# A change to a kernel

A Trainium2 kernel in raw Bass. Each change is traced through the code before it is run; then its result is given, and at the end why.

## The inputs

From the reference program:

~~~python
D_MODEL = 1024
BATCH = 1
SEQ = 1024
DEPTH = 1
GLA_HEADS = 4
GLA_DK = 128
GLA_DV = 256
GLA_GATE_RANK = 16
GLA_TAU = 16.0
GLA_CHUNK = 64
MLA_HEADS = 8
MLA_Q_RANK = 384
MLA_KV_RANK = 256
MLA_NOPE = 128
MLA_ROPE = 64
MLA_V = 128
ROPE_THETA = 10000.0
ATTN_BLOCK = 128
D_FF = 2816
CONV_WIDTH = 3
DN_ALPHA = (2.0 * DEPTH) ** 0.25
DN_BETA = (8.0 * DEPTH) ** -0.25
LN_EPS = 1e-5
RMS_EPS = 1e-6
IN_SPLITS = (
    GLA_HEADS * GLA_DK,
    GLA_HEADS * GLA_DK,
    GLA_HEADS * GLA_DV,
    GLA_GATE_RANK,
    GLA_HEADS * GLA_DV,
    MLA_Q_RANK,
    MLA_KV_RANK,
    MLA_ROPE,
    D_MODEL,
    D_MODEL,
)
D_IN = sum(IN_SPLITS)
kernel_name = "hybrid_gla_mla_convffn_deepnorm"
_drawn_inputs = setup_inputs
def setup_inputs(seed: int = 0) -> dict:
    key = jax.random.key(seed)
    ks = jax.random.split(key, 24)
    f32 = jnp.float32
    L = DEPTH
    def w(k, shape, fan_in, scale=1.0):
        return jax.random.normal(k, shape, f32) * (scale * fan_in ** -0.5)
    def gain(k, shape):
        return 1.0 + 0.02 * jax.random.normal(k, shape, f32)
    def bias(k, shape):
        return 0.02 * jax.random.normal(k, shape, f32)
    x = jax.random.normal(ks[0], (BATCH, SEQ, D_MODEL), f32)
    offs = jax.random.randint(ks[1], (BATCH, 1), 0, 4096, dtype=jnp.int32)
    positions = (offs + jnp.arange(SEQ, dtype=jnp.int32)[None, :]).astype(jnp.int32)
    return {
        "x": x,
        "positions": positions,
        "w_in": w(ks[2], (L, D_MODEL, D_IN), D_MODEL),
        "gla_w_gate_up": w(ks[3], (L, GLA_GATE_RANK, GLA_HEADS * GLA_DK), GLA_GATE_RANK),
        "gla_b_gate": bias(ks[4], (L, GLA_HEADS * GLA_DK)),
        "gla_norm_g": gain(ks[5], (L, GLA_DV)),
        "w_gla_o": w(ks[6], (L, GLA_HEADS * GLA_DV, D_MODEL), GLA_HEADS * GLA_DV),
        "mla_q_norm_g": gain(ks[7], (L, MLA_Q_RANK)),
        "mla_w_uq": w(ks[8], (L, MLA_Q_RANK, MLA_HEADS * (MLA_NOPE + MLA_ROPE)), MLA_Q_RANK),
        "mla_kv_norm_g": gain(ks[9], (L, MLA_KV_RANK)),
        "mla_w_ukv": w(ks[10], (L, MLA_KV_RANK, MLA_HEADS * (MLA_NOPE + MLA_V)), MLA_KV_RANK),
        "w_mla_o": w(ks[11], (L, MLA_HEADS * MLA_V, D_MODEL), MLA_HEADS * MLA_V),
        "w_out": w(ks[12], (L, D_MODEL, D_MODEL), D_MODEL, DN_BETA),
        "ln1_g": gain(ks[13], (L, D_MODEL)),
        "ln1_b": bias(ks[14], (L, D_MODEL)),
        "w_up": w(ks[15], (L, D_MODEL, 2 * D_FF), D_MODEL),
        "conv_w": w(ks[16], (L, CONV_WIDTH, 2 * D_FF), CONV_WIDTH),
        "conv_b": bias(ks[17], (L, 2 * D_FF)),
        "w_down": w(ks[18], (L, D_FF, D_MODEL), D_FF, DN_BETA),
        "ln2_g": gain(ks[19], (L, D_MODEL)),
        "ln2_b": bias(ks[20], (L, D_MODEL)),
    }
def setup_inputs(seed=0):
    import zlib
    import numpy as np
    out = dict(_drawn_inputs(seed))
    spreads = {}
    factors = {'gla_w_gate_up': 3.326,
     'gla_b_gate': 21.68,
     'gla_norm_g': 43.037,
     'mla_q_norm_g': 8.0,
     'mla_kv_norm_g': 8.0,
     'ln1_b': 2.749,
     'conv_b': 6.995,
     'ln2_g': 8.036,
     'ln2_b': 8.359}
    for name, (base, spread) in spreads.items():
        noise = np.random.default_rng([zlib.crc32(name.encode()), seed]).standard_normal(out[name].shape)
        drawn = base * np.exp(spread * noise) if base else spread * noise
        out[name] = __import__('jax').numpy.asarray(drawn.astype(out[name].dtype))
    for name, factor in factors.items():
        out[name] = (out[name] * factor).astype(out[name].dtype)
    return out
~~~

## The kernel

This version passes the check below. Parts that the changes do not touch are left out, as marked.

~~~python
from contextlib import ExitStack
import concourse.bass as bass
from concourse import mybir
F32 = mybir.dt.float32
F32R = mybir.dt.float32r
I32 = mybir.dt.int32
ALU = mybir.AluOpType
ACT = mybir.ActivationFunctionType
AX = mybir.AxisListType.X
P = 128
HALF = 512
D, S = 1024, 1024
KT, TT = D // P, S // P
GH, DK, DV, RANK, TAU, CHUNK = 4, 128, 256, 16, 16.0, 64
MH, QR, KR, NOPE, ROPE, MV = 8, 384, 256, 128, 64, 128
# ... lines 16 to 25 left out
C_V = C_K + GH * DK
C_R = C_V + GH * DV
C_OG = C_R + RANK
C_CQ = C_OG + GH * DV
C_KR = C_CQ + QR + KR
# ... lines 31 to 36 left out
class Chain:
    def __init__(self, eng, sem):
        self.eng, self.sem, self.n = eng, sem, 0
    def done(self, ins):
        ins.then_inc(self.sem, 1)
        self.n += 1
        return self.n
    def wait(self, value=None):
        self.eng.wait_ge(self.sem, self.n if value is None else value)
def block_kernel(nc, x, positions, w_in, gla_w_gate_up, gla_b_gate, gla_norm_g, w_gla_o, mla_q_norm_g,
# ... lines 47 to 49 left out
    with ctx:
# ... lines 51 to 79 left out
        ident = creg("ident", [P, P])
        mask_gla = creg("mask_gla", [P, P])
        zero_col = creg("zero_col", [P, 1])
        b_gate = creg("b_gate", [P, GH])
        norm_g = creg("norm_g", [P, 2])
        lat_g = creg("lat_g", [P, QKT + KVT])
        small = creg("small", [P, 64])
        eps_rms = creg("eps_rms", [P, 1])
        QK = KT // 2
        areg = Region(A0, 64 * KB)
        xT_hi = areg("xT_hi", [P, KT, S], F32R)
        xT_lo = areg("xT_lo", [P, KT, S], F32R)
        xT_raw = nc.alloc_sbuf_tensor_at("xT_raw", [P, KT, S], F32, offset=A0 + 32 * KB)
        def put(name, shape, kb, dt=F32, home=R0):
            return nc.alloc_sbuf_tensor_at(name, list(shape), dt, offset=home + kb * KB)
# ... lines 95 to 99 left out
        xs1 = [put(f"xs1_{u}", (P, HALF), 64 + 2 * u) for u in range(2)]
        xs2 = [put(f"xs2_{u}", (P, HALF), 68 + 2 * u) for u in range(2)]
        xp1 = [put(f"xp1_{u}", (P, HALF), 72 + 2 * u) for u in range(2)]
        xp5 = [put(f"xp5_{u}", (P, HALF), 76 + 2 * u) for u in range(2)]
# ... lines 104 to 117 stand in the diff
        oT_st = [put(f"oT_st{i}", (P, HALF), 80 + 2 * i) for i in range(2)]
        r = Region(R0 + 84 * KB, 4 * KB)
        state = r("state", [P, DV])
        att = [r(f"att{i}", [P, P]) for i in range(2)]
        kst = [r(f"kst{i}", [P, P]) for i in range(2)]
        sq_junk = r("sq_junk", [P, DV])
        ss = [small[:, 0:8], small[:, 16:24]]
        rs = [small[:, 8:16], small[:, 24:32]]
# ... lines 126 to 130 left out
        pos_i = creg("pos_i", [P, TT], I32)
        ifreq = creg("ifreq", [P, HR])
        lat_fm = [put(f"lat_fm{c}", (P, S), 64 + 4 * c if c < 4 else 44) for c in range(QKT + KVT)]
        sqq, sqk = put("sqq", (P, S), 48), put("sqk", (P, S), 52)
# ... lines 135 to 140 stand in the diff
        kab_st = [put("ka_st", (P, S), 8, F32R), put("kb_st", (P, S), 80, F32R)]
        d_og = dram("d_og", [GH * DV, S])
        d_ogs = dram("d_ogs", [GH * DV, S])
# ... lines 144 to 168 left out
        qr_rot = [r(f"qr_rot{i}", [P, MH, ROPE]) for i in range(2)]
# ... lines 170 to 255 left out
        win = w_in[0].rearrange("(k p) c -> p k c", p=P)
        def wbuf(n):
            return n % 2 if n < down0 else (n + 1) % 2
        def raw_at(n):
            return w_raw[wbuf(n)] if n else rk_raw
        def raw(n, k, c):
            return raw_at(n)[:, 0:k * c].rearrange("p (k c) -> p k c", k=k)
# ... lines 263 to 270 stand in the diff
            slot(("v", h), KT, DV, (0, DV, win[:, :, C_V + h * DV:C_V + (h + 1) * DV]))
        wglo = w_gla_o[0].rearrange("(k p) c -> p k c", p=P)
        for i in range(4):
            slot(("gl", i), 4, HALF, (0, HALF, wglo[:, 4 * (i // 2):4 * (i // 2) + 4, i % 2 * HALF:(i % 2 + 1) * HALF]))
        uq = mla_w_uq[0].rearrange("(k p) (h c) -> p k h c", p=P, c=NOPE + ROPE)
        ukv = mla_w_ukv[0].rearrange("(k p) (h c) -> p k h c", p=P, c=NOPE + MV)
        slot(("rope", 0), QKT, MH * ROPE, *[(h * ROPE, ROPE, uq[:, :, h, NOPE:]) for h in range(MH)])
        slot(("vall", 0), KVT, MH * MV, *[(h * MV, MV, ukv[:, :, h, NOPE:]) for h in range(MH)])
        for h in range(MH):
            slots.append((("mla", h), QKT + KVT, P, (("q", uq[:, :, h, 0:NOPE]), ("k", ukv[:, :, h, 0:NOPE]))))
        for j in range(4):
            slot(("mlao", j), KT, 256, (0, 256, w_mla_o[0].rearrange("(k p) c -> p k c", p=P)[:, :, j * 256:(j + 1) * 256]))
        wout = w_out[0].rearrange("(k p) c -> p k c", p=P)
        WOUT = [(th, dh, part) for th in range(2) for dh in range(2) for part in ((1, 0) if th and dh else (0, 1))]
        for j, (th, dh, part) in enumerate(WOUT):
            slot(("wout", j), 4, HALF, (0, HALF, wout[:, 4 * part:4 * part + 4, dh * HALF:(dh + 1) * HALF]))
# ... lines 287 to 289 left out
        NEAR, FAR = slice(0, HALF), slice(HALF, D)
# ... lines 291 to 301 left out
        XPAIRS = 7
        XPRODUCTS = 14 * XPAIRS
        XTILES = [C_GA + i * P for i in range(8)] + [C_GB + i * P for i in range(8)]
        XTILES += [C_OG + i * P for i in range(8)] + [C_CQ + i * P for i in range(4)]
        X_BANK = (0, 4, 1, 5, 2, 6, 3, 7)
# ... lines 307 to 324 left out
        PAIRS = FT // 2
        PRODUCTS = 14 * PAIRS
# ... lines 327 to 352 left out
        consts = sem("consts")
        tile_in = [sem(f"tile_in{t}") for t in range(TT)]
        par_landed = sem("par_landed")
        xt_done = sem("xt_done")
        mm = sem("mm")
        ev_a = sem("ev_a")
# ... lines 359 to 371 left out
        for half in range(2):
            group(("gate", 0, half), "a")
        for half in range(2):
# ... lines 375 to 380 left out
        for h in range(GH):
            for t in range(TT):
# ... lines 383 to 388 left out
                if h < GH - 1:
# ... lines 390 to 411 left out
        for ev in groups:
            cnt[ev] += 1
            ev_at.append(({"a": ev_a, "v": ev_v}[ev], cnt[ev]))
        def bank_no(g):
            return g % 4 if g < first8 else (g - first8) % 8
# ... lines 417 to 427 stand in the diff
        sig_st = [sem("sig_st0"), sem("sig_st1")]
        ld_in = [sem("ld_in0"), sem("ld_in1")]
        ga_in = [sem("ga_in0"), sem("ga_in1")]
# ... lines 431 to 464 left out
        MO_ORDER = (2, 0, 1) + tuple(range(3, 16))
# ... lines 466 to 589 left out
        def _(sp):
# ... lines 591 to 595 left out
            def slot_load(n):
                name, k, c, parts = slots[n]
                if name[0] == "mla":
                    at = 0
                    for what, src in parts:
                        kk = QKT if what == "q" else KVT
                        dst = w_raw[wbuf(n)][:, at * P:(at + kk) * P].rearrange("p (k c) -> p k c", k=kk)
                        sp.dma_start(dst, src).then_inc(w_landed[wbuf(n)], 16)
                        at += kk
                else:
                    for c0, cc, src in parts:
                        sp.dma_start(raw(n, k, c)[:, :, c0:c0 + cc], src).then_inc(w_landed[wbuf(n)], 16)
            def x_load(m, u, second):
                at = w_raw[u][:, second * 2 * HALF:(second + 1) * 2 * HALF].rearrange("p (k c) -> p k c", k=KT)
                c0 = XTILES[2 * (2 * m + u) + second]
                sp.dma_start(at, win[:, :, c0:c0 + P]).then_inc((upv_in if second else upg_in)[u], 16)
            def parameters(part):
                if part == 0:
# ... lines 614 to 620 stand in the diff
                        sp.dma_start(b_gate[:, :], gla_b_gate[0].rearrange("(j p) -> p j", p=P)).then_inc(par_landed, 16)
                        sp.dma_start(norm_g[:, :], gla_norm_g[0].rearrange("(j p) -> p j", p=P)).then_inc(par_landed, 16)
                    if part == 2:
                        sp.dma_start(lat_g[:, 0:QKT], mla_q_norm_g[0].rearrange("(j p) -> p j", p=P)).then_inc(par_landed, 16)
                        sp.dma_start(ln_cols[:, 0, :], ln1_g[0].rearrange("(j p) -> p j", p=P)).then_inc(par_landed, 16)
                        sp.dma_start(ln_cols[:, 1, :], ln1_b[0].rearrange("(j p) -> p j", p=P)).then_inc(par_landed, 16)
                        sp.dma_start(lat_g[:, QKT:], mla_kv_norm_g[0].rearrange("(j p) -> p j", p=P)).then_inc(par_landed, 16)
# ... lines 628 to 648 left out
            sp.wait_ge(sm["up_mm"], XPRODUCTS - 8)
            slot_load(0)
            sp.wait_ge(sm["up_w"], XPRODUCTS)
            for n in range(1, down0):
# ... lines 653 to 669 left out
                if slots[n][0] == ("gl", 3):
                    sp.wait_ge(sm["ms_io"], 48)
                    sp.wait_ge(lat_out, 16)
                    sp.wait_ge(sm["ou_mm"], GH * TT)
# ... lines 674 to 694 left out
            def f_store(m):
                last = m == PAIRS - 1
                for what, src, landed, made in (("A11", up_g[0][0], f_out[0], 3 if last else 1), ("A22", up_g[1][1], f_rest, 2 if last else 4),
                                                ("A12", up_g[1][0], f_out[1], 4)):
                    sp.wait_ge(sm["f_ok"], 4 * m + made)
                    sp.dma_start(d_f[DN.index(what), m], src[:, :]).then_inc(landed, 16)
                sp.wait_ge(sm["f_sums"], m + 1)
                for what, src, landed in (("S1", f_sum[0], s_out), ("S3", up_g[0][1], f_rest), ("S2", f_sum[1], s_out), ("S4", f_sum[2], s_out)):
                    sp.dma_start(d_f[DN.index(what), m], src[:, :]).then_inc(landed, 16)
# ... lines 704 to 721 left out
            def h_loads(m):
                j0 = 2 * m - 2
                half = j0 // TT
                if j0 % TT == 0:
# ... lines 726 to 730 left out
                    for src, dst in ((ln1_g, h_g), (ln1_b, h_b)):
                        sp.dma_start(dst[:, :], src[0].partition_broadcast(P)[:, half * HALF:(half + 1) * HALF]).then_inc(hg_in, 16)
# ... lines 733 to 747 left out
            for t in range(TT):
                sp.wait_ge(sm["ln_n"], t + 1)
                sp.dma_start(d_h[t * P:(t + 1) * P, :], h_tok[:, t, :]).then_inc((h_near if t < 4 else h_far)[0], 16)
            for m in range(PAIRS):
                if m + 1 < PAIRS:
                    for u in range(2):
                        sp.wait_ge(*s_made(m, "S3", u))
                        sp.wait_ge(sm["up_w"], XPRODUCTS + place(m, "S4", u) + 1)
# ... lines 756 to 760 left out
                if m + 1 < PAIRS:
                    for u in range(2):
                        sp.wait_ge(sm["up_w"], XPRODUCTS + 14 * m + 13 + u)
# ... lines 764 to 767 left out
            sp.wait_ge(sm["up_mm"], XPRODUCTS + place(PAIRS - 1, "A12", 1) + 1)
# ... lines 769 to 775 left out
            sp.wait_ge(sm["up_mm"], XPRODUCTS + place(PAIRS - 1, "S1", 1) + 1)
# ... lines 777 to 779 left out
            sp.wait_ge(sm["up_mm"], XPRODUCTS + place(PAIRS - 1, "S2", 1) + 1)
# ... lines 781 to 783 left out
            sp.wait_ge(sm["up_mm"], XPRODUCTS + place(PAIRS - 1, "S3", 1) + 1)
# ... lines 785 to 788 left out
            sp.wait_ge(sm["up_mm"], DN0)
# ... lines 790 to 811 left out
            sp.wait_ge(sm["ln2_end"], 2)
            sp.dma_start(out[0, 7 * P:8 * P, HALF:D], z[7][:, HALF:D]).then_inc(sm["out_stored"], 16)
        @block.gpsimd
        def _(pool):
            ms = Chain(pool, consts)
            ms.done(nc.gpsimd.memset(zero_col[:, :], 0.0))
            ms.done(nc.gpsimd.memset(ident[:, :], 1.0))
            ms.done(nc.gpsimd.memset(mask_gla[:, :], 1.0))
            ms.wait()
            ms.done(nc.gpsimd.affine_select(ident[:, :], ident[:, :], pattern=[[-1, P]], compare_op=ALU.is_equal,
                                            fill=0.0, base=0, channel_multiplier=1))
            ms.done(nc.gpsimd.affine_select(mask_gla[:, :], mask_gla[:, :], pattern=[[1, P]], compare_op=ALU.is_ge,
                                            fill=0.0, base=0, channel_multiplier=-1))
            ms.wait()
            ms.done(nc.gpsimd.memset(mask_gla[0:CHUNK, CHUNK:P], 0.0))
            ms.done(nc.gpsimd.memset(ones64[:, :], 1.0))
# ... lines 828 to 833 stand in the diff
                nc.gpsimd.tensor_tensor(x_ring(g, True), x_operand(g), x_ring(g).bitcast(F32), ALU.subtract).then_inc(sm["up_w"], 1)
            def x_sum(dst, a, b, op):
                nc.gpsimd.tensor_tensor(dst, a, b, op).then_inc(sm["s_ok"], 1)
            def x_s1(m, u):
# ... lines 838 to 877 left out
            def split_part(n, part, parts):
                name, k, c, _ = slots[n]
                step = k * c // parts
                w = slice(part * step, (part + 1) * step)
                b = wbuf(n)
                src = raw_at(n)
                if part == 0:
                    pool.wait_ge(w_landed[b], landed_value[n])
                    if n >= down0 and n < down0 + 2:
                        pool.wait_ge(sm["up_mm"], XPRODUCTS + (PRODUCTS - 4 if n == down0 else PRODUCTS))
                    elif n >= 2:
# ... lines 889 to 894 stand in the diff
                if part == parts - 1:
                    low.then_inc(w_split, 1)
                else:
                    wc.done(low)
            def rope_low(t):
                pool.wait_ge(sm["qr_hi"], t + 1)
                nc.gpsimd.tensor_tensor(qr_hl[t % 3][:, :, ROPE:2 * ROPE].bitcast(F32R), qr_rot[t % 2][:, :, :],
                                        qr_hl[t % 3][:, :, 0:ROPE], ALU.subtract).then_inc(sm["rot_ok"], 1)
# ... lines 903 to 928 left out
            ms.wait()
# ... lines 930 to 947 left out
            def up_low(g):
                pool.wait_ge(sm["up_hi"], XPRODUCTS + g + 1)
                nc.gpsimd.tensor_tensor(ring(g, True), operand(g), ring(g).bitcast(F32), ALU.subtract).then_inc(sm["up_w"], 1)
# ... lines 951 to 955 left out
            def s24_sums(m, u):
# ... lines 957 to 959 left out
                pool.wait_ge(sm["up_w"], XPRODUCTS + place(m, "A12", u) + 1)
                w_sum(s4_sb[u], w_raw[u][:, HALF:2 * HALF], s2_sb[u][:, :], ALU.subtract)
            def s3_sum(m, u):
                pool.wait_ge(sm["up_w"], XPRODUCTS + place(m, "S1", u) + 1)
# ... lines 964 to 994 left out
        def _(pe):
# ... lines 996 to 999 left out
            def split3(out_ap, terms, start=True, stop=True, more=False):
                for i, (ah, al, bh, bl) in enumerate(terms):
                    pe.matmul(out_ap, ah, bh, start=start and i == 0, stop=False, skip_group_check=more)
                    pe.matmul(out_ap, ah, bl, start=False, stop=False, skip_group_check=more)
                    last = pe.matmul(out_ap, al, bh, start=False, stop=stop and i == len(terms) - 1, skip_group_check=more)
                return last
# ... lines 1006 to 1009 left out
            def feature_group(kind, name, c0, c, half):
                n = need(name)
                free(kind)
                hs = slice(half * HALF, (half + 1) * HALF)
                split3(bank(kind)[0:c, :], [(w_part(n, k, c0, c), w_part(n, k, c0, c, True), xT_hi[:, k, hs], xT_lo[:, k, hs])
                                            for k in range(KT)]).then_inc(mm, 1)
            def qk_group(h, j):
                feature_group(("qk", h, j), ("qk", h), j // 2 * P, P, j % 2)
            def v_group(h, j):
                n = need(("v", h))
                kind = ("v", h, j)
                free(kind)
                for i in range(2):
                    t = 2 * j + i
                    last = split3(bank(kind)[:, i * DV:(i + 1) * DV],
                                  [(xT_hi[:, k, t * P:(t + 1) * P], xT_lo[:, k, t * P:(t + 1) * P],
                                    w_part(n, k, 0, DV), w_part(n, k, 0, DV, True)) for k in range(KT)])
                last.then_inc(mm, 1)
            def transposes(kind, srcs):
                free(kind)
                for i, s_ap in enumerate(srcs):
                    last = pe.transpose(bank(kind)[:, i * P:(i + 1) * P], s_ap, ident[:, :])
                last.then_inc(mm, 1)
            def gates(h):
# ... lines 1034 to 1040 stand in the diff
                if i >= 1:
                    pe.wait_ge(sm["att_ok"], i)
                    pe.wait_ge(sm["kst_ok"], i)
                c = slice(t * P, (t + 1) * P)
# ... lines 1045 to 1047 left out
                pe.transpose(psum[7][:, 0:P], k[:, t, 1:3, :], ident[:, :]).then_inc(sm["att_mm"], 1)
# ... lines 1049 to 1061 left out
            pe.wait_ge(consts, 5)
            for t in range(4):
                pe.wait_ge(tile_in[t], 16)
                for k in range(KT):
                    last = pe.transpose(psum[X_BANK[k]][:, t * P:(t + 1) * P], x_tok[t][:, k * P:(k + 1) * P], ident[:, :])
                    if t == 3:
                        last.then_inc(xt_done, 1)
            def x_rows_t(k, bk):
                for j in range(4):
                    last = pe.transpose(psum[bk][:, j * P:(j + 1) * P], x_tok[4 + j][:, k * P:(k + 1) * P], ident[:, :])
                last.then_inc(xt_done, 1)
            UP_BANK = {"A11": 0, "A12": 0, "S1": 1, "S4": 1, "S2": 3, "S3": 2, "A22": 2}
            def x_product(m, what, u, js=range(QK)):
# ... lines 1075 to 1077 left out
                last = split3(up_bank(u, UP_BANK[what]),
                              [(wh[:, j * P:(j + 1) * P], wl[:, j * P:(j + 1) * P], *x_moving(what, j)) for j in js],
                              start=what in ("A11", "S1", "S2", "S3") and js[0] == 0, stop=js[-1] == QK - 1, more=what in ("A12", "S4", "A22"))
                if js[-1] == QK - 1:
                    last.then_inc(sm["up_mm"], 1)
            pe.wait_ge(*xd("lo", 3))
            for u in range(2):
                pe.wait_ge(*xa("raw", u))
                x_product(0, "A11", u)
            pe.wait_ge(*xd("raw", 3))
# ... lines 1088 to 1091 left out
            pe.wait_ge(*xa("raw", 5))
            pe.wait_ge(*xd("raw", 7))
# ... lines 1094 to 1106 left out
            for m in range(XPAIRS):
                for what in order(m):
                    for u in range(2):
# ... lines 1110 to 1125 left out
                        if what == "A22":
                            if m == 0:
                                pe.wait_ge(*xd("t4_lo", QK - 1))
                            pe.wait_ge(*xu_made(m, "c22", u))
# ... lines 1130 to 1155 stand in the diff
            for j in range(4):
                kind = ("ls", j)
                free(kind)
                pe.matmul(bank(kind)[0:1, :], ones_m[:, 0:1], (sqq, sqk)[j // 2][:, j % 2 * HALF:(j % 2 + 1) * HALF], start=True, stop=True).then_inc(mm, 1)
# ... lines 1160 to 1162 left out
            for j in range(4):
                m, half = divmod(j, 2)
                c0 = 0 if m else ROPE
# ... lines 1166 to 1169 left out
            def gla_o(out_ap, part, f, half, ks, start=True, stop=True):
                n = need(("gl", 2 * part + f // 4))
                hs = slice(half * HALF, (half + 1) * HALF)
                c0 = f % 4 * P
                return split3(out_ap, [(w_part(n, k, c0, P), w_part(n, k, c0, P, True), oT_hi[:, 4 * part + k, hs], oT_lo[:, 4 * part + k, hs])
                                       for k in ks], start=start, stop=stop)
            for h in range(GH):
                pe.wait_ge(sm["prep_done"], h + 1)
                for t in range(TT):
                    att_part(h, t)
                    if h < GH - 1 and t == 0:
# ... lines 1181 to 1190 left out
                    else:
                        for i in (2 * t, 2 * t + 1):
# ... lines 1193 to 1196 left out
                            gla_o(bank(("gp", i)), 0, f, half, range(4)).then_inc(mm, 1)
                    out_part(h, t)
            def o3_transposes(half):
                pe.wait_ge(sm["o_scaled"], GH + half)
                for vt in range(2):
                    if half:
                        pe.wait_ge(sm["o3_ev"], vt + 1)
                    for i in range(4):
                        last = pe.transpose(psum[6 + vt][:, i * P:(i + 1) * P], o_tok[1][:, 4 * half + i, vt * P:(vt + 1) * P], ident[:, :])
                    last.then_inc(sm["o3_mm"], 1)
            pe.wait_ge(sm["op_lo"], 8)
            for i in range(6):
                free(("go", i))
                if i == 4:
                    pe.wait_ge(sm["att_ok"], GH * TT)
                if i == 5:
                    pe.wait_ge(sm["o_ev"], GH * TT)
                gla_o(bank(("go", i)), 1, i // 2, i % 2, (0, 1), stop=False)
                if i == 3:
                    pe.wait_ge(sm["st_ev"], GH * TT)
                    pe.wait_ge(sm["kst_ok"], GH * TT)
                    o3_transposes(0)
            o3_transposes(1)
            for i in range(16):
                pe.wait_ge(sm["op_lo"], 12 if i % 2 else 10)
                if i < 6:
                    gla_o(bank(("go", i)), 1, i // 2, i % 2, (2, 3), start=False).then_inc(mm, 1)
# ... lines 1224 to 1227 left out
                gla_o(bank(("go", i)), 1, i // 2, i % 2, range(4)).then_inc(mm, 1)
            def project_terms(h, j):
                n = need(("mla", h))
                half, kts, k0 = j % 2, (QKT, KVT)[j // 2], (0, QKT)[j // 2]
                hs = slice(half * HALF, (half + 1) * HALF)
# ... lines 1233 to 1253 left out
            for t in range(TT + 2):
# ... lines 1255 to 1261 left out
                else:
                    for j in (2 * (t - TT), 2 * (t - TT) + 1):
                        free(("p0", j))
                        split3(bank(("p0", j)), project_terms(0, j)).then_inc(mm, 1)
# ... lines 1266 to 1271 left out
            def scores(s):
# ... lines 1273 to 1284 left out
                for c0 in range(0, w, HALF):
# ... lines 1286 to 1291 left out
                    last = pe.matmul(o, qrA[h % 2][:, q], kB[:, c], start=False, stop=True)
                last.then_inc(sm["s_mm"], 1)
            def probs_t(s):
                h, qb = block_at(s)
                pe.wait_ge(sm["p_norm"], s + 1)
                for g in range(1 if qb < 4 else 2):
# ... lines 1298 to 1300 left out
                    for kb in range(4 * g, min(qb + 1, 4 * g + 4)):
                        last = pe.transpose(psum[4 + tg % 2][:, (kb - 4 * g) * P:(kb - 4 * g + 1) * P],
                                            p_sb[s % 3][:, kb * P:(kb + 1) * P], ident[:, :])
                    last.then_inc(sm["t_mm"], 1)
            def values(s):
# ... lines 1306 to 1314 left out
                for kb in range(4 * sb + 4):
# ... lines 1316 to 1318 left out
                    last = pe.matmul(psum[6][:, c], vl[:, kb, :], pT_hi[:, kb, c], start=False, stop=kb == 4 * sb + 3)
                last.then_inc(sm["pv_mm"], 1)
            def mo_terms(g, ks):
                n = need(("mlao", g // 4))
                hs = mo_half(g)
# ... lines 1324 to 1357 left out
            def rows_t(half, k, bk):
                for j in range(4):
                    last = pe.transpose(psum[bk][:, j * P:(j + 1) * P], h_tok[:, 4 * half + j, k * P:(k + 1) * P], ident[:, :])
                last.then_inc(sm["hT_mm"], 1)
            for j, (th, dh, part) in enumerate(WOUT):
# ... lines 1363 to 1370 left out
                for t in range(4 * th, 4 * th + 4):
# ... lines 1372 to 1375 left out
                    last = split3(psum[4 * (1 - dh) + t % 4],
# ... lines 1377 to 1392 left out
            def product(m, what, u, js=range(QK)):
# ... lines 1394 to 1397 left out
                last = split3(up_bank(u, UP_BANK[what]),
# ... lines 1399 to 1451 left out
            def down(g, t):
# ... lines 1453 to 1463 left out
                last = split3(psum[bk], [(hi[:, c], lo[:, c], ring(PRODUCTS + g), ring(PRODUCTS + g, True))],
# ... lines 1465 to 1488 left out
        def _(ve):
            vc = Chain(ve, vs)
            def op(ins):
                vc.done(ins)
                vc.wait()
            def split_lo(lo, src, hi, s_=None):
                return nc.vector.tensor_tensor(lo, src, hi.bitcast(F32), ALU.subtract)
# ... lines 1496 to 1587 left out
            def x_add3(m, u):
                ve.wait_ge(sm["up_mm"], x_place(m, "S3", u) + 1)
# ... lines 1590 to 1606 left out
            def gate_scan(h, first):
# ... lines 1608 to 1616 left out
                vc.wait()
# ... lines 1618 to 1623 left out
            def prep_q(h):
# ... lines 1625 to 1630 left out
                vc.wait()
# ... lines 1632 to 1655 left out
            def o_norm(h):
# ... lines 1657 to 1662 left out
                for part in range(parts):
                    ts = slice(part * n, (part + 1) * n)
                    o = o_tok[h % 2][:, ts, :]
                    V.tensor_tensor(o, o, rs[h % 2][:, ts].unsqueeze(2).broadcast_to((P, n, DV)), ALU.mult).then_inc(sm["o_scaled"], 1)
            def oT_group(h, j):
                vt, half = divmod(j, 2)
                hs = slice(half * HALF, (half + 1) * HALF)
                kind = ("oT", h, j)
                ve.wait_ge(mm, gid[kind] + 1)
# ... lines 1672 to 1678 left out
                else:
                    dst = oT_raw[:, 4 + vt, hs]
                V.scalar_tensor_tensor(dst, bank(kind), norm_g[:, vt:vt + 1], og_s[:, vt, hs], ALU.mult, ALU.mult).then_inc(ev_v, 1)
            def o_low(n, k, half):
                hs = slice(half * HALF, (half + 1) * HALF)
                ve.wait_ge(sm["op_hi"], n)
                split_lo(oT_lo[:, k, hs], oT_raw[:, k, hs], oT_hi[:, k, hs]).then_inc(sm["op_lo"], 1)
            def rotate(x1, x2, cs, sn, r1, r2, t1, t2, last_read):
                vc.done(V.tensor_tensor(t1, x1, cs, ALU.mult))
                vc.done(V.tensor_tensor(t2, x2, sn, ALU.mult))
                vc.wait()
                op(V.tensor_tensor(r1, t1, t2, ALU.subtract))
                vc.done(V.tensor_tensor(t1, x2, cs, ALU.mult))
                last_read(V.tensor_tensor(t2, x1, sn, ALU.mult))
                op(V.tensor_tensor(r2, t1, t2, ALU.add))
# ... lines 1694 to 1699 stand in the diff
            gate_scan(0, True)
            gate_scan(0, False)
            ve.wait_ge(sm["sins"], 2)
            ve.wait_ge(*ev_at[gid[("krT", 1)]])
            rot = kr_tok[:, :, :]
            rotate(kr_tok[:, :, 0:HR], kr_tok[:, :, HR:ROPE], cos[:, :, :], sin[:, :, :],
                   kst3[:, :, 0:HR], kst3[:, :, HR:ROPE], rtmp[:, :, :], rtmp2[:, :, :], chain_read)
            op(V.tensor_copy(rot, kst3[:, :, 0:ROPE]))
            op(V.tensor_copy(kst3[:, :, 0:ROPE].bitcast(F32R), rot))
            vc.done(V.tensor_tensor(kst3[:, :, ROPE:2 * ROPE].bitcast(F32R), rot, kst3[:, :, 0:ROPE], ALU.subtract))
            V.tensor_copy(kst3[:, :, 2 * ROPE:3 * ROPE], kst3[:, :, 0:ROPE]).then_inc(sm["kst3_ok"], 1)
# ... lines 1711 to 1713 left out
            vc.wait()
# ... lines 1715 to 1719 left out
            for h in range(GH):
                for t in range(TT):
# ... lines 1722 to 1727 left out
                    if h < GH - 1:
# ... lines 1729 to 1749 left out
            for j in range(4):
                half, vt = divmod(j, 2)
                hs = slice(half * HALF, (half + 1) * HALF)
                ve.wait_ge(sm["o3_mm"], j + 1)
                if j == 0:
                    ve.wait_ge(sm["og_in"], 16 * GH)
# ... lines 1756 to 1764 left out
            for i in range(16):
# ... lines 1766 to 1771 left out
                V.tensor_tensor(m_st[i % 2][:, :], bank(("go", i)), ga_st[i % 2][:, :], ALU.mult).then_inc(ev_v, 1)
# ... lines 1773 to 1776 left out
            def pj_low(h, j):
                u = 4 * (h - 1) + j
                ve.wait_ge(sm["pj_hi"], u + 1)
                dst, hs = (qT, kT)[j // 2][h % 2], slice(j % 2 * HALF, (j % 2 + 1) * HALF)
                split_lo(dst[1][:, hs], psum[7], dst[0][:, hs]).then_inc(sm["pj_lo"], 1)
            h3 = (P, MH, HR)
            def rope_turn(t):
# ... lines 1784 to 1795 left out
                V.tensor_copy(qr_hl[t % 3][:, :, 0:ROPE].bitcast(F32R), R_[:, :, :]).then_inc(sm["qr_hi"], 1)
            for t in range(3):
                rope_turn(t)
            for t in range(TT + 2):
                if t < TT:
                    for q2 in range(2):
                        g = 2 * t + q2
                        ve.wait_ge(sm["va_hi"], g + 1)
                        split_lo(v_st[g % 3][1][:, :], bank(("va", t, q2)), v_st[g % 3][0][:, :]).then_inc(ev_v, 1)
                else:
                    for j in (2 * (t - TT), 2 * (t - TT) + 1):
                        ve.wait_ge(sm["p0_hi"], j + 1)
                        dst, hs = (qT, kT)[j // 2][0], slice(j % 2 * HALF, (j % 2 + 1) * HALF)
                        split_lo(dst[1][:, hs], bank(("p0", j)), dst[0][:, hs]).then_inc(ev_v, 1)
# ... lines 1810 to 1858 left out
            for i in range(17):
# ... lines 1860 to 1865 left out
                    V.tensor_tensor(mx[i % 2][:, :], mo_bank(i), sgb_st[i % 2][:, :], ALU.mult).then_inc(sm["mo_ev"], 1)
                    ve.wait_ge(sm["mo_ev"], i + 1)
                    V.tensor_tensor(mx[i % 2][:, :], mx[i % 2][:, :], mm_st[i % 2][:, :], ALU.add).then_inc(sm["mix_ok"], 1)
                if i >= 1:
                    g = MO_ORDER[i - 1]
                    f, hs = g // 2, mo_half(g)
# ... lines 1872 to 1900 left out
                    V.scalar_tensor_tensor(h_tok[:, t, c], h_tok[:, t, c], ALPHA, psum[4 * (1 - dh) + t % 4], ALU.mult, ALU.add).then_inc(sm["wo_ev"], 1)
# ... lines 1902 to 2112 left out
            def dn_sums(what, m):
# ... lines 2114 to 2121 left out
                else:
                    src = (wd11 if what == "t3" else wd21)[m]
# ... lines 2124 to 2166 left out
            for g in range(6, DN_STEPS):
# ... lines 2168 to 2180 left out
                if 64 <= g < 72:
                    row = (g - 64) // 2
# ... lines 2183 to 2204 left out
        def _(ac):
            A = nc.scalar
            sc = Chain(ac, as_)
            def op(ins):
                sc.done(ins)
                sc.wait()
# ... lines 2211 to 2258 left out
            def x_evict(m, what, u):
# ... lines 2260 to 2268 left out
                src = up_bank(u, {"C11": 0, "C12": 1, "C21": 2, "C22": 3}[what])
# ... lines 2270 to 2365 left out
            def got(kind):
                ac.wait_ge(mm, gid[kind] + 1)
                return bank(kind)
            def gate_logs(h):
# ... lines 2370 to 2372 left out
                for half in range(2):
                    hs = slice(half * HALF, (half + 1) * HALF)
                    src = got(("gate", h, half))
                    sc.done(A.activation(b[:, hs], src, ACT.Identity, bias=b_gate[:, h:h + 1]))
                    A.activation(gb_e[:, hs], src, ACT.Abs, bias=b_gate[:, h:h + 1]).then_inc(ev_a, 1)
                sc.wait()
# ... lines 2379 to 2381 left out
            def gate_exps(h):
# ... lines 2383 to 2387 left out
                sc.wait()
                A.activation(b[:, :], b[:, :], ACT.Exp, scale=-1.0 / TAU).then_inc(sm["gate_exp"], 1)
            def qk_group(h, j):
                dst, half = (q_all[h % 2][:, :, 0:3:2, :], k_all[h % 2][:, :, 0:3:2, :])[j // 2], j % 2
                A.copy(dst[:, 4 * half:4 * half + 4, :, :], got(("qk", h, j)).rearrange("p (t c i) -> p t c i", c=2, i=CHUNK)).then_inc(ev_a, 1)
            def v_group(h, j):
# ... lines 2394 to 2405 stand in the diff
                A.copy(kr_tok[:, 4 * half:4 * half + 4, :], got(("krT", half))[:, 0:4 * 96].rearrange("p (a b) -> p a b", a=4)[:, :, 32:96]).then_inc(ev_a, 1)
            ac.wait_ge(lat_in, 64)
            square(0, sqq)
            square(1, sq_t[0])
# ... lines 2410 to 2412 left out
            A.copy(lat_fm[4][:, HALF:S], got(("rk", 1, 1))).then_inc(ev_a, 1)
            ac.wait_ge(*ev_at[gid[("rk", 1, 1)]])
# ... lines 2415 to 2419 left out
            for j in range(4):
                A.activation(ms_row[0:1, j * HALF:(j + 1) * HALF], got(("ls", j))[0:1, :], ACT.Copy, scale=1.0 / (QR, KR)[j // 2]).then_inc(ev_a, 1)
            for j in range(4):
                v_group(0, j)
            for j in range(4):
                m, half = divmod(j, 2)
                A.copy(kab_st[m][:, half * HALF:(half + 1) * HALF], got(("kT", j))).then_inc(ev_a, 1)
# ... lines 2427 to 2431 left out
            def op_load(half):
                hs = slice(half * HALF, (half + 1) * HALF)
                for k in range(4):
                    ac.dma_start(oT_raw[:, k, hs], d_og[k * P:(k + 1) * P, hs]).then_inc(sm["op_in"], 16)
            def o_high(k, half):
                hs = slice(half * HALF, (half + 1) * HALF)
                A.copy(oT_hi[:, k, hs], oT_raw[:, k, hs]).then_inc(sm["op_hi"], 1)
# ... lines 2439 to 2441 left out
            for h in range(GH):
                for t in range(TT):
# ... lines 2444 to 2454 left out
                    if 1 <= h <= 2 and t in (1, 2):
                        for j in (2 * t - 2, 2 * t - 1):
                            u = 4 * (h - 1) + j
                            vt, half = divmod(j, 2)
                            row = (h - 1) * DV + vt * P
                            ac.wait_ge(*ev_at[gid[("oT", h - 1, j)]])
                            ac.dma_start(d_og[row:row + P, half * HALF:(half + 1) * HALF], oT_st[u % 2][:, :]).then_inc(oT_out[u % 2], 16)
# ... lines 2462 to 2485 left out
                    else:
                        for g in (2 * t, 2 * t + 1):
                            A.copy(part_sb[g][:, :], got(("gp", g))).then_inc(ev_a, 1)
# ... lines 2489 to 2498 left out
                    sc.wait()
# ... lines 2500 to 2561 left out
            def mix_load(i):
                g = MO_ORDER[i]
                f, hs = g // 2, mo_half(g)
# ... lines 2565 to 2632 left out
            for g in range(16):
                ac.wait_ge(sm["mix_ok"], g + 1)
                f, hs = MO_ORDER[g] // 2, mo_half(MO_ORDER[g])
# ... lines 2636 to 2899 left out
~~~

## The check

Each version is built for the chip and then run in the instruction-level simulator with its race detector on. The run must end, and the outputs must be finite and agree with the reference within bounds. A version can fail by a data race, a semaphore race, a deadlock, NaN or inf, wrong values, a read of memory that it has not written, or a refusal by the build. The simulator fills memory that was never written with NaN and refuses most reads of bytes that still belong to an earlier tile. The race detector takes semaphore waits and drains, with what follows from them, as order. Queue order serves between TensorE's matmuls and transposes, except in the row-tile case below; on another engine it does not order a compute instruction's write after an earlier compute instruction's read, whatever the distance. It also counts as data races, when nothing orders them, two engines on one PSUM bank and 32-partition quadrant, reads included; two matmuls from different row tiles of one tiling mode into one bank and quadrant; and two Pool instructions in which different Q7 cores both read or both write the same 16 partitions, the cores being counted from each operand's start partition. A wait on an engine's compute instruction covers its earlier compute instructions. Most reads of SBUF or PSUM bytes last written under another tensor's name are refused, padding included.

## Change 1, to the kernel above

~~~diff
--- before.py
+++ after.py
@@ -104,14 +104,17 @@
         x_st = [put(f"x_st{i}", (P, HALF), 80 + 2 * i) for i in range(2)]
         cw_rows = put("cw_rows", (2 * FT, 4, P), 84)
         rtmp, rtmp2 = put("rtmp", (P, TT, HR), 86), put("rtmp2", (P, TT, HR), 87)
-        w_gate = put("w_gate", (RANK, GH * DK), 88)
+        w_gate = put("w_gate", (P, GH * DK), 88, F32R)
+        wg_raw = put("wg_raw", (P, GH * DK), 88)
+        wg_hi, wg_lo = put("wg_hi", (P, GH * DK), 56, F32R), put("wg_lo", (P, GH * DK), 58)
         cos, sin = put("cos", (P, TT, HR), 90), put("sin", (P, TT, HR), 91)
         rk_raw = put("rk_raw", (P, 2048), 0)
         q_all = [put(f"q_all{i}", (P, TT, 3, CHUNK), 6 * i) for i in range(2)]
         k_all = [put(f"k_all{i}", (P, TT, 3, CHUNK), 12 + 6 * i) for i in range(2)]
         gb_b = [put(f"gb_b{i}", (P, S), 24 + 4 * i) for i in range(2)]
         gb_e, gb_n = put("gb_e", (P, S), 32), put("gb_n", (P, S), 36)
-        rk_fm = put("rk_fm", (P, S), 40)
+        rk_fm = put("rk_fm", (P, S), 40, F32R)
+        rk_kr = put("rk_kr", (96, S), 60)
         og_s = put("og_s", (P, 2, S), 48)
         v_tok = put("v_tok", (P, TT, DV), 56)
         o_tok = [put(f"o_tok{i}", (P, TT, DV), 64 + 8 * i) for i in range(2)]
@@ -135,6 +138,7 @@
         sq_t = [put(f"sq_t{i}", (P, S), (28, 56)[i]) for i in range(2)]
         ms_row = put("ms_row", (1, 2 * S), 72)
         ms_tok = small[:, 40:40 + 2 * TT]
+        is_hi, is_lo = small[:, 56:57], small[:, 57:58]
         rs_b = [put("rs_bq", (P, S), 68), put("rs_bk", (P, S), 28)]
         kr_tok = put("kr_tok", (P, TT, ROPE), 6)
         kst3 = put("kst3", (P, TT, 3 * ROPE), 18)
@@ -263,8 +267,8 @@
         slots = []
         def slot(name, k, c, *parts):
             slots.append((name, k, c, parts))
-        slot(("rk", 0), KT, 224, (0, 32, win[:, :, C_R:C_R + 32]), (32, ROPE, win[:, :, C_KR:C_KR + ROPE]),
-             (96, P, win[:, :, C_CQ + 512:C_CQ + 640]))
+        slot(("rk", 0), KT, 256, (0, 32, win[:, :, C_R:C_R + 32]), (32, ROPE, win[:, :, C_KR:C_KR + ROPE]),
+             (P, P, win[:, :, C_CQ + 512:C_CQ + 640]))
         for h in range(GH):
             slot(("qk", h), KT, 2 * DK, (0, DK, win[:, :, C_Q + h * DK:C_Q + (h + 1) * DK]),
                  (DK, DK, win[:, :, C_K + h * DK:C_K + (h + 1) * DK]))
@@ -417,11 +421,12 @@
         earlier = [max([p for p in range(g) if bank_no(p) == bank_no(g)], default=None) for g in range(len(groups))]
         def bank(kind):
             return psum[bank_no(gid[kind])]
-        PARAMS = 12
+        PARAMS = 15
+        RANKS = (0, RANK, 96, 96 + RANK)
         names = ("gate_l gate_scan gate_exp prep_done att_mm att_ok kst_ok ou_mm o_ev st_ev norm_v norm_s x_ev sq_ok ms_step ms_io c_ok c_high c_low og_in op_in op_near o3_mm o3_ev "
                  "o_scaled qr_own mask_ok pr_ok p0_hi va_hi qr_hi lat_sq op_hi op_lo "
                  "rot_ok kst3_ok sins angs s_mm nb_ok p_exp p_norm t_mm pt_hi pt_lo pv_mm om_ev pj_mm pj_hi pj_lo "
-                 "mo_mm mo_ev mix_ok ln_n ln_r ln2_n ln2_r ln2_g ln2_end mix_hi mix_lo wo_mm wo_ev ln_v ln_s "
+                 "mo_mm mo_ev mix_ok ln_n ln_r rk_hi gate_in ln2_g ln2_end mix_hi mix_lo wo_mm wo_ev ln_v ln_s "
                  "hT_mm up_mm fs_hi fs_lo dn_mm dn_ev ln2_v ln2_s ln2_ok ad2 vd2 "
                  "f_sums s_ok up_hi up_w snap u_sum t_pool g_id g_c g_si v_id v_c f_ok t_dve t_act h_stored par_mm par_ok out_stored ").split()
         sm = {n: sem(n) for n in names}
@@ -614,7 +619,9 @@
                     for k in range(3):
                         sp.dma_start(cw_rows[:, k, :], conv_w[0, k].rearrange("(j p) -> j p", p=P)).then_inc(par_landed, 16)
                     sp.dma_start(cw_rows[:, 3, :], conv_b[0].rearrange("(j p) -> j p", p=P)).then_inc(par_landed, 16)
-                    sp.dma_start(w_gate[:, :], gla_w_gate_up[0]).then_inc(par_landed, 16)
+                    sp.wait_ge(consts, 15)
+                    for row in RANKS:
+                        sp.dma_start(wg_raw[row:row + RANK, :], gla_w_gate_up[0]).then_inc(par_landed, 16)
                 with nc.allow_non_contiguous_dma("a few hundred parameters, once"):
                     if part == 1:
                         sp.dma_start(pos_i[:, :], positions[0].rearrange("(t p) -> p t", p=P)).then_inc(par_landed, 16)
@@ -828,6 +835,14 @@
             ms.done(nc.gpsimd.memset(eps_rms[:, :], RMS_EPS))
             ms.done(nc.gpsimd.memset(eps_ln[:, :], LN_EPS))
             ms.done(nc.gpsimd.memset(ones_m[:, :], 1.0))
+            ms.done(nc.gpsimd.memset(wg_raw[:, :], 0.0))
+            ms.done(nc.gpsimd.memset(is_hi, 0.0))
+            ms.done(nc.gpsimd.memset(is_lo, 1.0))
+            ms.wait()
+            for row in RANKS[0::2]:
+                ms.done(nc.gpsimd.memset(small[row:row + RANK, 56:57], 1.0))
+                ms.done(nc.gpsimd.memset(small[row:row + RANK, 57:58], 0.0))
+            ms.wait()
             wc = Chain(pool, w_high)
             def x_low(g):
                 pool.wait_ge(sm["up_hi"], g + 1)
@@ -889,6 +904,11 @@
                         pool.wait_ge(*used_at(n - 2))
                     else:
                         pool.wait_ge(sm["up_mm"], XPRODUCTS if n else XPRODUCTS - 10)
+                    if n == 0:
+                        rank = raw(0, KT, 256)
+                        for row in RANKS[1:]:
+                            wc.done(nc.gpsimd.tensor_copy(rank[:, :, row:row + RANK], rank[:, :, 0:RANK]))
+                        wc.wait()
                 wc.done(nc.gpsimd.tensor_copy(w_hi[b][:, w], src[:, w]))
                 wc.wait()
                 low = nc.gpsimd.tensor_tensor(w_lo[b][:, w], src[:, w], w_hi[b][:, w].bitcast(F32), ALU.subtract)
@@ -1034,7 +1054,7 @@
                 for half in range(2):
                     kind = ("gate", h, half)
                     free(kind)
-                    pe.matmul(bank(kind), w_gate[:, h * DK:(h + 1) * DK], rk_fm[0:RANK, half * HALF:(half + 1) * HALF],
+                    pe.matmul(bank(kind), w_gate[:, h * DK:(h + 1) * DK], rk_fm[:, half * HALF:(half + 1) * HALF],
                               start=True, stop=True).then_inc(mm, 1)
             def att_part(h, t):
                 i = h * TT + t
@@ -1130,26 +1150,27 @@
                         x_product(m, what, u)
             last_m = XPAIRS - 1
             pe.wait_ge(*x_out(last_m, "C11", 0))
-            feature_group(("rk", 0, 0), ("rk", 0), 0, 96, 0)
+            feature_group(("rk", 0, 0), ("rk", 0), 0, P, 0)
             pe.wait_ge(*xp("b12_lo", QK - 1))
             pe.wait_ge(*x_out(last_m, "C12", 0))
-            feature_group(("rk", 0, 1), ("rk", 0), 0, 96, 1)
+            feature_group(("rk", 0, 1), ("rk", 0), 0, P, 1)
             pe.wait_ge(*x_out(last_m, "C21", 0))
-            feature_group(("rk", 1, 0), ("rk", 0), 96, P, 0)
+            feature_group(("rk", 1, 0), ("rk", 0), P, P, 0)
             pe.wait_ge(par_landed, 16 * PARAMS)
             for k in range(4):
                 last = pe.transpose(psum[7][:, k * 2 * FT:(k + 1) * 2 * FT], cw_rows[:, k, :], ident[0:2 * FT, 0:2 * FT])
             last.then_inc(sm["par_mm"], 1)
             pe.wait_ge(*ev_at[gid[("rk", 0, 1)]])
+            pe.wait_ge(sm["gate_in"], 3)
             gates(0)
             for half in range(2):
                 kind = ("krT", half)
                 free(kind)
                 for i in range(4):
                     t = 4 * half + i
-                    last = pe.transpose(bank(kind)[:, i * 96:(i + 1) * 96], rk_fm[0:96, t * P:(t + 1) * P], ident[0:96, 0:96])
+                    last = pe.transpose(bank(kind)[:, i * 96:(i + 1) * 96], rk_kr[:, t * P:(t + 1) * P], ident[0:96, 0:96])
                 last.then_inc(mm, 1)
-            feature_group(("rk", 1, 1), ("rk", 0), 96, P, 1)
+            feature_group(("rk", 1, 1), ("rk", 0), P, P, 1)
             for j in range(4):
                 qk_group(0, j)
             pe.wait_ge(sm["sq_ok"], 2)
@@ -1694,6 +1715,18 @@
             def chain_read(ins):
                 vc.done(ins)
                 vc.wait()
+            def rank_low(half):
+                hs = slice(half * HALF, (half + 1) * HALF)
+                ve.wait_ge(sm["rk_hi"], half + 1)
+                split_lo(rk_fm[96:P, hs], bank(("rk", 0, half))[96:P, :], rk_fm[96:P, hs]).then_inc(sm["gate_in"], 1)
+            ve.wait_ge(sm["up_mm"], XPRODUCTS)
+            ve.wait_ge(par_landed, 16 * PARAMS)
+            op(V.tensor_copy(wg_hi[:, :], wg_raw[:, :]))
+            op(split_lo(wg_lo[:, :], wg_raw[:, :], wg_hi[:, :]))
+            op(V.tensor_scalar(wg_hi[:, :], wg_hi[:, :].bitcast(F32), is_hi, None, ALU.mult))
+            V.scalar_tensor_tensor(w_gate[:, :], wg_lo[:, :], is_lo, wg_hi[:, :].bitcast(F32), ALU.mult, ALU.add).then_inc(sm["gate_in"], 1)
+            rank_low(0)
+            rank_low(1)
             ve.wait_ge(sm["par_mm"], 1)
             V.tensor_copy(cw[:, :, :], psum[7][:, 0:8 * FT].rearrange("p (a b) -> p a b", a=4)).then_inc(sm["par_ok"], 1)
             V.tensor_scalar(lat_g[:, 0:QKT], lat_g[:, 0:QKT], -ATT_SCALE, None, ALU.mult).then_inc(sm["par_ok"], 1)
@@ -2394,12 +2427,16 @@
                 A.copy(v_tok[:, 2 * j:2 * j + 2, :], got(("v", h, j)).rearrange("p (a b) -> p a b", a=2)).then_inc(ev_a, 1)
             def square(c, dst):
                 A.activation(dst[:, :], lat_fm[c][:, :], ACT.Square).then_inc(sm["lat_sq"], 1)
-            A.copy(rk_fm[0:96, 0:HALF], got(("rk", 0, 0))[0:96, :]).then_inc(ev_a, 1)
+            def rank_out(half):
+                src, hs = got(("rk", 0, half)), slice(half * HALF, (half + 1) * HALF)
+                A.copy(rk_fm[:, hs], src).then_inc(sm["rk_hi"], 1)
+                A.copy(rk_kr[0:96, hs], src[0:96, :]).then_inc(ev_a, 1)
+            rank_out(0)
             for i in range(2):
                 ac.wait_ge(sig_st[i], 16 * 4 * XPAIRS)
             for c in range(4):
                 ac.dma_start(lat_fm[c][:, :], d_lat[c * P:(c + 1) * P, :]).then_inc(lat_in, 16)
-            A.copy(rk_fm[0:96, HALF:S], got(("rk", 0, 1))[0:96, :]).then_inc(ev_a, 1)
+            rank_out(1)
             A.copy(lat_fm[4][:, 0:HALF], got(("rk", 1, 0))).then_inc(ev_a, 1)
             gate_logs(0)
             for half in range(2):
~~~

### Trace

1. The hunks, in order.
- `w_gate` becomes (128, 512) F32R at R0+88 KB; `wg_raw` is a second name at the same offset; `wg_hi` at 56 KB and `wg_lo` at 58 KB, 2 KB each.
- `rk_fm` becomes F32R; new `rk_kr` (96, 1024) at 60 to 64 KB.
- `is_hi`, `is_lo` are columns 56 and 57 of `small`.
- Slot `("rk", 0)` goes from 224 to 256 columns; the third part moves from column 96 to 128.
- `PARAMS` 12 to 15; `RANKS` = (0, 16, 96, 112); semaphores `ln2_n`, `ln2_r` give way to `rk_hi`, `gate_in`.
- SP waits `consts` >= 15, then four DMAs into rows of `wg_raw`.
- Pool: three memsets, a wait, four memsets, a wait.
- Pool, slot 0: three copies of columns 0:16 into 16:32, 96:112, 112:128.
- The gate matmul contracts over 128 partitions.
- PE: `rk` groups are 128 wide, a wait on `gate_in` >= 3, transposes read `rk_kr`.
- DVE: builds `w_gate`; `rank_low` reads PSUM partitions 96:128.
- ACT: `rank_out` makes two copies out of each `("rk", 0, half)` bank.

2. Counts. `PARAMS`: one DMA becomes four, 12 + 3 = 15, which agrees. `consts`: three memsets (3), two selects (5), the mask memset (6), `ones64` (7), two `eps` memsets and `ones_m` (10), the three new memsets (13), the loop over rows 0 and 96 (17). The hunk opens at line 828 directly after `ones64` at 827, so nothing is missing between them. The memset of `wg_raw` is increment 11, and a wait on an engine's compute instruction covers its earlier compute instructions, so `sp.wait_ge(consts, 15)` orders the DMAs after the memset. PE's `wait_ge(consts, 5)` is unaffected.

3. Pool memsets. The loop writes `small[0:16]` and `small[96:112]` in columns 56 and 57, after `ms.wait()` has covered the full-column memsets. Do two of them collide across Q7 cores? With cores counted from the start partition, both row blocks go to the first core, and the blocks are different partitions. The pair for one row block uses the same core. Columns 56 and 57 lie past `ms_tok` (40:56).

4. Who orders DVE's read of `is_hi` and `is_lo` after increments 16 and 17? `consts` >= 15 covers rows 0:16 only. DVE also waits `up_mm` >= `XPRODUCTS`; `up_w` is raised by Pool's `x_low`, traced after the final `ms.wait()`. PE's wait on `up_w` is in lines left out; if it stands there, the chain closes.

5. Slot 0. 8 × 256 = 2048 columns, which equals `rk_raw` (128, 2048). The DMAs write columns 0:32, 32:96 and 128:256; columns 96:128 come from the Pool copies at 96 and 112, after `pool.wait_ge(w_landed[b], ...)`. `wc.wait()` stands before the copy into `w_hi`. The three copies share a source on all 128 partitions with the same cores and have disjoint destinations. Every column is written under the name `rk_raw` before the split.

6. Values. PSUM rows 0:16, 16:32, 96:112, 112:128 all hold r. `rk_fm` rows 0:32 keep hi(r), and rows 96:128 become lo(r). `is_hi` is 1 on rows 0:16 and 96:112, `is_lo` is 1 elsewhere, so `w_gate` holds hi, lo, hi, lo on the four blocks and 0 on rows 32:96 from the memset. The product is (hi+lo)(w) × (hi+lo)(r), and the rope rows 32:96 meet zeros. The arithmetic is right.

7. Names at 88 KB. `wg_raw` is memset, loaded and read twice under its own name; each read is wrapped in `op`, which waits. `w_gate` is then written whole by the `scalar_tensor_tensor` and read by PE after `gate_in` >= 3 (one from that instruction, one from each `rank_low`). All three increments come from DVE in queue order. `wg_hi` and `wg_lo` overlap `v_tok` and `sq_t[1]` at 56 KB; ACT writes those after `gate_logs(0)`, whose `got` follows the gate matmul and so follows `gate_in`. `rk_kr` (60 to 64 KB) overlaps `v_tok`; `v_group(0, j)` follows the `krT` transposes through `mm`. The earlier tenants of 56 to 64 KB are in lines 95 to 99, left out.

8. Operands of `rank_low`: one PSUM input on partitions 96:128, one SBUF input and the output on 96:128, four-byte types. The Trainium skill (PSUM — Partial Sum Buffer) allows VectorE one tensor input from PSUM. The read and in-place rewrite of `rk_fm[96:P, hs]` follow ACT's write through `ve.wait_ge(sm["rk_hi"], half + 1)`.

9. Does DVE's read of the bank overlap ACT's second read? For half 0, ACT issues `A.copy(rk_fm[:, hs], src).then_inc(sm["rk_hi"], 1)`, then `A.copy(rk_kr[0:96, hs], src[0:96, :]).then_inc(ev_a, 1)`. DVE starts at `rk_hi` = 1, with the second copy possibly running on the same bank. The second copy reads partitions 0:96, quadrants 0 to 2; DVE reads 96:128, quadrant 3. The same page of the Trainium skill states that different quadrants of one bank may be accessed together, and the check counts per bank and quadrant. The first copy, which does touch quadrant 3, is covered by `rk_hi`. No conflict here, and half 1 is alike at `rk_hi` = 2.

10. Is the bank overwritten before DVE has read it? `free` waits for the earlier group's `ev_at`, presumably `ev_a` here, which says nothing of DVE. Banks go `g % 4`. The group list is partly left out; PE's issue order is rk(0,0), rk(0,1), rk(1,0), gate 0, gate 1, krT 0, krT 1, rk(1,1). The first three wait on `x_out` of C11, C12 and C21, three banks; neither rk(0,1) nor rk(1,0) is shown to share a bank with rk(0,0). Every later group is issued after `pe.wait_ge(sm["gate_in"], 3)`, which covers both `rank_low` reads. The `cw_rows` transposes before that wait write `psum[7]`. The wait closes the reuse.

11. Deadlock? PE reaches `gate_in` after issuing both rk groups and `par_mm`. DVE needs `up_mm`, `par_landed` >= 240 and `rk_hi` 1 and 2. ACT's `rank_out(1)` needs `mm` and `sig_st`, as the replaced copy did; neither depends on `gate_in` in the printed lines. Pool's first 15 increments wait on Pool alone. `krT` reads `rk_kr` after `ev_at[("rk", 0, 1)]`, raised by the last copy.

12. Build. The F32R gate matmul has F32R operands written by DVE and ACT, 128 × 128 by 128 × 512, one bank. Pool memsets start at partitions 0 and 96. Uses of `ln2_n` and `ln2_r` appear in no printed line, and the semaphore count is unchanged.

13. Weighing. No printed line shows a fault. The riskiest new access is DVE's read of `bank(("rk", 0, half))[96:P, :]` beside ACT's copy: the slice `src[0:96, :]` keeps the quadrants apart and `pe.wait_ge(sm["gate_in"], 3)` holds back the next writer. The remaining risk lies in unprinted lines: the tenants of 56 to 64 KB and the order behind `is_hi`. The version is expected to pass.

Verdict before the run: it passes the check (chance of passing: 70 in 100).

### Result

The version passed the check. It also gave the right result on a Trainium2 chip.

## Why change 1 passed

A near version failed with a data race:

~~~text
RaceCondition: Serialization hazard (Pool instruction with Q7 core 0 writing SBUF partitions 96-111 then Pool instruction with Q7 core 6 writing SBUF partitions 96-111): the earlier instruction is Pool instruction #22 and engine Pool is only synchronized with Pool instructions through #18 when the current instruction issues; two Q7 cores both reading, or both writing, the same 16 SBUF partitions at the same time can corrupt data and hang the Pool engine (seen on trn2 hardware). Make the Pool engine wait for the earlier instruction's completion before it issues the current one.
Earlier instruction:
[cut]
~~~

From that version to this one:

~~~diff
--- before.py
+++ after.py
@@ -843,4 +843,5 @@
                 ms.done(nc.gpsimd.memset(small[row:row + RANK, 56:57], 1.0))
                 ms.done(nc.gpsimd.memset(small[row:row + RANK, 57:58], 0.0))
+            ms.wait()
             wc = Chain(pool, w_high)
             def x_low(g):
~~~

The weak place is on Pool, in the loop over `RANKS[0::2]`. Two of its four memsets write `small[row:row + RANK, ...]` with `row` = 96. By the check's rule, cores are counted from the operand's start partition, so core 0 writes partitions 96-111 there, while a 128-partition Pool write gives them to core 6 (96 / 16). The message forbids that pair unless a wait separates them, even on different bytes.

The `ms.wait()` after the loop, at `consts` = 17, is that wait. The near version lacks it. Its message has Pool synchronised through #18 and the earlier instruction at #22. The gap of four fits the four memsets, so #22 is likely the memset of column 57 at row 96. The later instruction is cut from the message; it is likely the first full-width Pool write that follows, such as the one in `x_low`. Memsets that start at partition 0 keep core and partition aligned and form no such pair among themselves.

This version was right on a chip; no chip run of the near version is shown.

The trace in hindsight. Steps 9 and 10 carried the forecast, but the risk that the near run exposes was half examined. Step 3 applied the core count among the loop's memsets and noted the wait before them; it never compared the row-96 memsets with the next full-width Pool write. Step 4 cited the final `ms.wait()` only for DVE's read of `is_hi`, and step 13 ranked the PSUM read as riskiest.

Step 4 (PE's wait on `up_w`), step 7 (earlier tenants of 56 to 64 KB, the write of `sq_t[1]`), step 10 (bank numbers, `free`) and step 12 (`ln2_n`, `ln2_r`) rested on left-out lines or a guess. The pass settles these doubts for the check.

To carry over. When a change adds a Pool instruction whose operand starts at a partition other than 0, work out which Q7 core the check assigns to those partitions, and look for a wait on both sides of it, towards the previous and the next full-width Pool instruction, whatever tensor they write.
